# A change to a kernel

A Trainium2 kernel in Tile. Each change is traced through the code before it is run; then its result is given, and at the end why.

## The inputs

From the reference program:

~~~python
D_MODEL = 1024
BATCH = 1
SEQ = 512
DEPTH = 1
GRID_W = 64
CTX_LEN = 256
EPS = 1e-6
MLA_HEADS = 4
MLA_Q_LORA = 256
MLA_KV_LORA = 128
MLA_NOPE = 128
MLA_ROPE = 64
MLA_V = 128
MLA_WIDTH = MLA_HEADS * MLA_V
ROPE_BASE = 10000.0
ATTN_BLOCK = 128
HG_HEADS = 4
HG_K = 128
HG_V = 64
HG_WIDTH = HG_HEADS * HG_V
HG_CHUNK = 64
FN_GROUPS = 4
FN_GROUP_DIM = 64
FN_WIDTH = FN_GROUPS * FN_GROUP_DIM
MIX_WIDTH = MLA_WIDTH + HG_WIDTH + FN_WIDTH
FFN_HIDDEN = -(-8 * D_MODEL // (3 * 256)) * 256
O_CQ = 0
O_CKV = O_CQ + MLA_Q_LORA
O_KR = O_CKV + MLA_KV_LORA
O_HQ = O_KR + MLA_ROPE
O_HFF = O_HQ + HG_HEADS * HG_K
O_HFB = O_HFF + HG_HEADS * HG_K
O_HI = O_HFB + HG_HEADS * HG_K
O_HG = O_HI + HG_WIDTH
O_FN = O_HG + HG_WIDTH
IN_WIDTH = O_FN + FN_WIDTH
DEPTH_2 = 2
D_FF = 4 * D_MODEL
NORM_EPS = 1e-6
N_EVEN = (DEPTH_2 + 1) // 2
N_ODD = DEPTH_2 // 2
GDN_HEADS = 8
GDN_HEAD_DIM = 64
GDN_WIDTH = GDN_HEADS * GDN_HEAD_DIM
GDN_CONV = 4
GDN_CHUNK = 64
SC_CONV = 3
NSA_HEADS = 16
def setup_inputs(seed=0):
    out = dict(first_inputs(seed))
    for name, value in second_inputs(seed + 1).items():
        if name != "x":
            out[name + "_2"] = value
    return out
def setup_inputs(seed=0):
    import zlib
    import numpy as np
    out = dict(_drawn_inputs(seed))
    spreads = {}
    factors = {'norm1_g': 4.46,
     'q_norm_g': 8.0,
     'kv_norm_g': 8.0,
     'hg_norm_g': 7.572,
     'mix_norm_2': 38.477,
     'mlp_norm_2': 200.0,
     'final_norm_2': 190.141,
     'ev_o_norm_2': 200.0,
     'od_cmp_pos_2': 200.0,
     'norm2_g': 8.0,
     'od_cmp_k_w1_2': 23.272,
     'od_cmp_k_w2_2': 23.176,
     'od_w_in_2': 8.0,
     'od_cmp_v_w1_2': 8.0,
     'od_cmp_v_w2_2': 8.0,
     'od_w_out_2': 8.0}
    for name, (base, spread) in spreads.items():
        noise = np.random.default_rng([zlib.crc32(name.encode()), seed]).standard_normal(out[name].shape)
        drawn = base * np.exp(spread * noise) if base else spread * noise
        out[name] = jnp.asarray(drawn.astype(out[name].dtype))
    for name, factor in factors.items():
        out[name] = (out[name] * factor).astype(out[name].dtype)
    return out
~~~

## The kernel

This version passes the check below. Parts that the changes do not touch are left out, as marked.

~~~python
import math
from contextlib import ExitStack
from itertools import islice
import concourse.bass as bass
import concourse.tile as tile
from concourse import mybir
F32 = mybir.dt.float32
F32R = mybir.dt.float32r
U32 = mybir.dt.uint32
I32 = mybir.dt.int32
AF = mybir.ActivationFunctionType
OP = mybir.AluOpType
# ... lines 13 to 45 left out
class Body:
    def __init__(self, tc, I, O, dbg=None, stop=None):
# ... lines 48 to 50 left out
        self.done = set()
# ... lines 52 to 59 left out
    def t(self, tag, shape, dtype=F32, name=None):
        return self.pools[tag].tile(list(shape), dtype, name=name or tag, tag=tag)
# ... lines 62 to 71 left out
    def split(self, hi, lo, src):
        self.nc.scalar.copy(hi, src)
        self.nc.vector.tensor_tensor(lo, src, hi.bitcast(F32), OP.subtract)
# ... lines 75 to 78 left out
    def wsplit(self, raw, kt, eng=None, keep=False):
        n = raw.shape[1]
        if keep:
            t = self.t("s", [128, 2, n], F32R, name="wkeep")
            hi, lo = t[:, 0], t[:, 1]
        else:
            hi = self.phi.tile([128, n], F32R, name="whi", tag="whi")
            lo = self.plo.tile([128, n], F32R, name="wlo", tag="wlo")
        self.nc.scalar.copy(hi, raw)
        (eng or self.nc.vector).tensor_tensor(lo, raw, hi.bitcast(F32), OP.subtract)
        return hi.rearrange("p (k w) -> p k w", k=kt), lo.rearrange("p (k w) -> p k w", k=kt)
    def wload(self, name, idx, kt, w, eng=None, keep=False):
        return self.wsplit(*self.wraw(name, idx, kt, w), eng, keep)
    def wplan(self, items, n=1):
        self.todo = iter(items)
        self.ahead = [self.wraw(*next(self.todo)) for _ in range(n)]
    def wnext(self, eng=None, keep=False):
        cur = self.ahead.pop(0)
        if not self.ahead:
            self.ahead = [self.wraw(*i) for i in islice(self.todo, 1)]
        return self.wsplit(*cur, eng, keep)
    def mm3(self, out, ahi, alo, bhi, blo, start, stop):
        mm = self.nc.tensor.matmul
        mm(out, ahi, bhi, start=start, stop=False)
        mm(out, alo, bhi, start=False, stop=False)
        mm(out, ahi, blo, start=False, stop=stop)
    def fmg(self, out, W, c0, cn, h, cols=slice(None), k0=0, last=True):
        wh, wl = W
        kt = wh.shape[1]
        for k in range(kt):
            self.mm3(out, wh[:, k, c0:c0 + cn], wl[:, k, c0:c0 + cn], h[0](k0 + k)[:, cols], h[1](k0 + k)[:, cols],
                     k0 + k == 0, last and k == kt - 1)
            yield
    def fm(self, *a, **k):
        for _ in self.fmg(*a, **k):
            pass
    def weave(self, heavy, lights):
        n, self.lights, self.done = 0, [[0, g] for g in lights], set()
        def due(e, force=False):
            return e[0] in self.done if isinstance(e[0], str) else force or e[0] <= n
# ... lines 119 to 129 left out
        with self.tc.manual_schedule(engines={mybir.EngineType.PE}):
            for need in heavy:
# ... lines 132 to 135 left out
                while need and need not in self.done:
# ... lines 137 to 142 left out
    def tmg(self, out, W, h, rows, cols=slice(None), k0=0, last=True):
        wh, wl = W
        kt = wh.shape[1]
        for k in range(kt):
            self.mm3(out, h[0](k0 + k)[:, rows], h[1](k0 + k)[:, rows], wh[:, k, cols], wl[:, k, cols],
# ... lines 148 to 150 left out
    def parts(self, hi, lo, n):
        return [lambda k: hi[k // n][:, k % n], lambda k: lo[k // n][:, k % n]]
# ... lines 153 to 161 left out
    def rsq_sm(self, ss, n, w):
        t = self.prs.tile([128, 3, 8], F32, name="rs", tag="rs")
# ... lines 164 to 187 left out
    def run(self):
        with ExitStack() as es:
# ... lines 190 to 196 left out
            self.prs = self.pool("rs", 2)
# ... lines 198 to 232 left out
    def mods(self):
# ... lines 234 to 239 left out
        self.mod1, self.mod2 = [self.mod_turn(pm[i], 1 + i) for i in range(2)]
# ... lines 241 to 252 left out
    def start(self):
# ... lines 254 to 284 left out
        self.wplan(self.block1_weights(), 2)
        raw.append(mod_load(1))
# ... lines 287 to 307 left out
        nc.vector.tensor_tensor(e, lb, lb, OP.subtract)
# ... lines 309 to 313 left out
        nc.vector.tensor_tensor(self.lb[:, 0], e, e, OP.subtract)
# ... lines 315 to 317 left out
        G, B = [self.p1.tile([128, 8, 2], F32, name=n) for n in ("G1", "B1")]
        bm = self.vcol("b_mod").rearrange("p (j k) -> p j k", k=8)
        def turn(h):
# ... lines 321 to 328 left out
            for j, t in enumerate((B, G)):
                nc.vector.tensor_tensor(t[:, ks], pt[:, 0, j], bm[:, j, ks, None].to_broadcast([128, 4, 2]), OP.add)
                nc.vector.tensor_tensor(t[:, ks], t[:, ks], pt[:, 1, j], OP.add)
            for i in range(2):
                nc.vector.scalar_tensor_tensor(G[:, ks, i], G[:, ks, i], 1.0, self.vcol("n1")[:, ks], op0=OP.add, op1=OP.mult)
        def modulate(i, ks, src, h):
            for k in ks:
                x, g, b = src(k), G[:, k, i:i + 1], B[:, k, i:i + 1]
                nc.scalar.activation(h[0](k), x, AF.Identity, scale=g, bias=b)
                nc.vector.tensor_scalar(x, x, g, b, op0=OP.mult, op1=OP.add)
                (nc.gpsimd if i or k > 4 and k % 2 else nc.vector).tensor_tensor(h[1](k), x, h[0](k).bitcast(F32), OP.subtract)
        def tokens():
            yield 2
            yield from norm(lambda k: xt[k // 4][:, k % 4], 512, nc.vector, 0)
            self.done.add("xn")
        def conditions():
            for h in range(2):
                yield from mod_half(pm[h], raw[h], 4 - 2 * h)
                yield from turn(h)
                if h == 0 and "xn" not in self.done:
                    yield "xn"
                modulate(0, range(4 * h, 4 * h + 4), lambda k: xt[k // 4][:, k % 4], self.hx)
                self.done.add(f"h{h}")
# ... lines 352 to 355 left out
            self.done.add("hc")
# ... lines 357 to 367 left out
    def block1_in(self, rest):
# ... lines 369 to 372 left out
        def gates(d):
            F, FC = self.t("s", [128, 4, 4, 128], name="F"), self.t("fc", [128, 2, 4, 128])
            n = 2 - d
            for m0 in range(0, 4, n):
                ms = range(m0, m0 + n)
                W, z = {}, {}
                for m in ms:
                    W[m], z[m] = self.wnext(), self.bank(name="z")
                    yield from self.fmg(z[m], W[m], 0, 128, self.hx)
                if m0 + d == 0:
                    yield "hc"
                for m in ms:
                    zc = self.bank(name="zc", tag="b" if d else f"hb{m % 2}")[:, :256]
                    yield from self.fmg(zc, W[m], 0, 128, self.hc)
                    self.gate(d, m, z[m], F, zc, FC)
            self.spawn(self.hg_direction(d, F, FC))
        def project(evac):
            z = self.bank(name="z")
            yield from self.fmg(z, self.wnext(), 0, 128, self.hx)
            evac(z)
        def token_major(ts, evac):
            W = [self.wnext() for i in range(2)]
            for t in ts:
# ... lines 396 to 400 left out
        def heavy():
            self.Q = self.t("s", [128, 4, 4, 128], name="Q")
            z = [self.bank(name="z") for _ in range(2)] + [self.bank(name="z", tag=f"hb{i}") for i in range(2)]
            for i in range(2):
                yield f"h{i}"
                W = [self.wnext(None if i else nc.gpsimd) for _ in range(2)]
                for m in range(4):
                    yield from self.fmg(z[m], W[m // 2], m % 2 * 128, 128, self.hx, k0=4 * i, last=i == 1)
# ... lines 409 to 419 left out
            for m in range(2):
                W = self.wnext()
                z = self.bank2(name="z")
                yield from self.fmg(z[:, :512], W, 0, 128, self.hx)
                yield from self.fmg(z[:, 512:768], W, 0, 128, self.hc)
# ... lines 425 to 479 left out
    def hg_direction(self, d, F4, FC):
# ... lines 481 to 510 left out
        def score(l):
            if l < 5:
                yield from within(l, a3)
            elif l == 5:
                ps = self.bank((128, 16, 32), name="sc", tag=f"hb{d}")
                for sb in ((0, 2), (1, 3))[d]:
                    rs, rt = slice(32 * sb, 32 * sb + 32), slice(32 * (sb ^ 1), 32 * (sb ^ 1) + 32)
                    for i in range(16):
                        nc.tensor.matmul(ps[rs, i], k3[:, i, rs], a3[:, i, rt], start=True, stop=True)
                    nc.scalar.copy(S5[rs], ps[rs])
                    yield 1
                yield 5
            else:
                rt = slice(64 - 64 * d, 128 - 64 * d)
                S6.append(self.t(f"hp{d}", [128, 16, 64], name="S6"))
# ... lines 526 to 534 left out
        for c in order:
# ... lines 536 to 541 left out
            for sb in ((0, 2), (1, 3))[d]:
                rs, rt = slice(32 * sb, 32 * sb + 32), slice(32 * (sb ^ 1), 32 * (sb ^ 1) + 32)
                nc.scalar.copy(ST[rs, :, rt], S5[rs, cc])
# ... lines 545 to 564 left out
        self.done.add(f"d{d}")
    def hg_read(self):
# ... lines 567 to 569 left out
        ps = self.bank2(name="rs").rearrange("p (i t) -> p i t", i=2)
# ... lines 571 to 575 left out
        for pr in range(2):
            o = self.oacc[pr]
            n = self.rsq_sm(self.by_token(ps[:, pr], lambda k: sq[pr], sel=self.bones[:, 0:128:64]), 64, 8)
            r.append(n.rearrange("p (t h) -> p t h", h=2))
# ... lines 580 to 587 left out
        self.done.add("hg")
    def fourier(self):
        AB = [[], []]
        for x in range(2):
            t = self.t("s", [128, 2, 2, 512], F32R, name="AB")
            for i in range(2):
                AB[i].append(t[:, i])
            ps = [self.bank(name="ab") for _ in range(2)]
            for kk in range(2):
                ch, cl = self.wnext()
                for f in range(2):
                    fs = slice(f * 128, f * 128 + 128)
                    for k in range(2):
                        self.mm3(ps[f], self.zf[0][:, 2 * kk + k, fs], self.zf[1][:, 2 * kk + k, fs], ch[:, k], cl[:, k],
# ... lines 602 to 605 left out
        ch, cl = self.wnext()
        M = self.t("s", [128, 2, 2, 512], F32R, name="mx")
        M = [M[:, 0], M[:, 1]]
        for f in range(2):
            ps = self.bank(name="mix")
            for x in range(2):
                self.mm3(ps, ch[:, x], cl[:, x], AB[0][x][:, f], AB[1][x][:, f], x == 0, x == 1)
                yield
            self.split(M[0][:, f], M[1][:, f], ps)
        W = self.wnext()
        cat = self.t("s", [128, 2, 2, 512], F32R, name="cat")
        self.cat_fn = [cat[:, 0], cat[:, 1]]
        for m in range(2):
            ps = self.bank(name="fn")
            yield from self.fmg(ps, W, m * 128, 128, [lambda k: M[0][:, k], lambda k: M[1][:, k]])
            self.split(self.cat_fn[0][:, m], self.cat_fn[1][:, m], ps)
    def rope(self, x, cos, sin, swap, n=512):
        nc = self.nc
        y = self.t("w", [128, n], name="rs")
# ... lines 625 to 628 left out
    def mla_prepare(self):
# ... lines 630 to 645 left out
        nc.scalar.activation(sq, self.cq[:, 0:2], AF.Square)
        yield 3
        r = self.bank2(name="ss")[:, :512]
        q = self.rsq_sm(self.by_token(r, lambda k: sq[:, k], 2), 256, 4)
        yield 6
        self.spread(r, q, self.t("w", [128, 512], name="D"))
        qn = self.t("s", [128, 2, 2, 512], F32R, name="qn")
        for k in range(2):
            t = self.cq[:, 2 + k]
            nc.vector.scalar_tensor_tensor(t, self.cq[:, k], self.vcol("qn", k), r, op0=OP.mult, op1=OP.mult)
            self.split(qn[:, 0, k], qn[:, 1, k], t)
        self.rope(self.kr[:, :512], cos, sin, swap)
        KS = self.t("s", [128, 2, 768], F32R, name="KS")
        KS = [KS[:, 0], KS[:, 1]]
        self.split(KS[0], KS[1], self.kr)
        q = [lambda k: qn[:, 0, k], lambda k: qn[:, 1, k]]
        W = self.wload("w_uqr", 0, 2, 256)
        QS = self.t("s", [128, 4, 512], F32R, name="QS")
        for pr in range(2):
            yield 5
            ps = self.bank2(name="qp")[:, :512]
            self.fm(ps, W, pr * 128, 128, q)
            t = self.t("w", [128, 512], name="qpe")
            nc.scalar.copy(t, ps)
            self.rope(t, cos, sin, swap)
            for i in range(2):
                a, b = slice(64 * i, 64 * i + 64), slice(64 - 64 * i, 128 - 64 * i)
                x = QS[:, 2 * pr + i]
                nc.scalar.copy(x[a], t[a])
                nc.vector.tensor_tensor(x[b], t[a], x[a].bitcast(F32), OP.subtract)
        self.kvn, self.qn, self.KS, self.QS = kvn, q, KS, QS
    def mla(self):
        nc = self.nc
        kvn, q = self.kvn, self.qn
        mV = [self.t("s2", [128, 3, 512], name="mV") for _ in range(2)]
        self.mV = lambda j, h: mV[j // 3][:, j % 3, h * 128:(h + 1) * 128]
        self.K, self.cat_at = [], []
        acc = self.t("o", [128, 512], name="acc")
        self.G2 = self.pc.tile([128, 8], F32, name="G2")
        self.halves = [slice(0, 256), slice(256, 512)]
        kv = [lambda k: kvn[:, 0:1].rearrange("p a t -> p (a t)"), lambda k: kvn[:, 1:2].rearrange("p a t -> p (a t)")]
        def head(h, WN):
            K = self.t("s", [128, 2, 768], F32R, name="KN")
            for c in (slice(0, 512), slice(512, 768)):
                ps = self.bank(name="kn")[:, :c.stop - c.start]
                yield from self.fmg(ps, self.W, h * 128, 128, kv, cols=c)
                self.split(K[:, 0, c], K[:, 1, c], ps)
            ps = self.bank(name="qn")
            if h % 2 == 0:
                self.QN = self.t("s", [128, 2, 2, 512], F32R, name="QN")
            QN = self.QN[:, h % 2]
            yield from self.fmg(ps, WN, h * 128, 128, q)
            self.split(QN[:, 0], QN[:, 1], ps)
            self.K.append((K, QN))
            self.done.add(f"K{h}")
        def out(i, q, c, W, ts=slice(0, 512), first=False):
            for m in range(2 * q, 2 * q + 2):
                z, x = (self.bank2 if i else self.bank)(name="z")[:, ts], self.x(m)[:, ts]
                yield from self.fmg(z, W, m % 2 * 128, 128, c, cols=ts)
                nc.vector.scalar_tensor_tensor(x, z, self.mod1[:, m, 0:1], x, op0=OP.mult, op1=OP.add)
                if i:
                    self.sumsq(acc[:, ts], x, m - 2 * q if first else 1)
        def heavy():
            self.W = W = self.wload("w_ukv", 0, 1, 1024)
            WN = self.wload("w_uqn", 0, 2, 512)
            yield from head(0, WN)
            for t in range(6):
                ps = self.bank(name="v")
                wh, wl = W
                self.mm3(ps, kv[0](0)[:, t * 128:t * 128 + 128], kv[1](0)[:, t * 128:t * 128 + 128], wh[:, 0, 512:], wl[:, 0, 512:], True, True)
                yield
                nc.scalar.copy(mV[t // 3][:, t % 3], ps)
            self.done.add("mV")
            yield from head(1, WN)
            yield "S0"
            yield from head(2, WN)
            yield "S1"
            yield from head(3, WN)
            xT = [self.t("s", [128, 4, 512], name="xT") for _ in range(2)]
            for k in range(4):
# ... lines 726 to 741 stand in the diff
                    self.spawn(self.block1_norm(ts))
        self.acc = acc
        self.weave(heavy(), [self.hg_read(), self.mla_units()])
    def mla_units(self):
        nc = self.nc
        scale = 1.0 / math.sqrt(192.0)
        units, S, P, PT = [(h, qt) for h in range(4) for qt in range(4)], {}, {}, {}
        def scores(n):
            h, qt = units[n]
            (K, QN), KS, QS = self.K[h], self.KS, self.QS[:, h]
            t = slice(qt * 128, qt * 128 + 128)
            S[n] = s = self.bank2(name="S")
            for c in (slice(0, 512), slice(512, 768)):
                self.mm3(s[:, c], QN[:, 0, t], QN[:, 1, t], K[:, 0, c], K[:, 1, c], True, False)
                for j in range(2):
                    nc.tensor.matmul(s[:, c], QS[:, t], KS[j][:, c], start=False, stop=j == 1)
            m = self.sm([128, 4], name="mx")
            nc.vector.reduce_max(m[:, 0:1], s[:, :768], AX.X)
            nc.vector.tensor_scalar(m[:, 1:2], m[:, 0:1], -scale, None, op0=OP.mult)
            P[n] = p = self.t("hp0", [128, 768], name="P")
            nc.scalar.activation(p, s[:, :768], AF.Exp, bias=m[:, 1:2], scale=scale, accum_out=m[:, 2:3])
            nc.vector.reciprocal(m[:, 3:4], m[:, 2:3])
            nc.vector.tensor_scalar(p, p, m[:, 3:4], None, op0=OP.mult)
        def turn(n):
            pt, p = S[n].rearrange("p (j t) -> p j t", j=8), P.pop(n)
            for j in range(6):
                nc.tensor.transpose(pt[:, j], p[:, j * 128:(j + 1) * 128], self.ident)
            PT[n] = self.t("hp1", [128, 6, 128], name="PTs")
            (nc.scalar.copy if n % 2 else nc.vector.tensor_copy)(PT[n], pt[:, :6])
        def values(n):
            h, qt = units[n]
            if (h % 2, qt) == (0, 0):
                cat = self.t("s", [128, 2, 2, 512], F32R, name="cat")
                self.cat_at.append([cat[:, 0], cat[:, 1]])
            o, p, t = S.pop(n).rearrange("p (j t) -> p j t", j=8)[:, 7], PT.pop(n), slice(qt * 128, qt * 128 + 128)
            for j in range(6):
                nc.tensor.matmul(o, self.mV(j, h), p[:, j], start=j == 0, stop=j == 5)
            hi, lo = self.cat_at[-1]
            self.split(hi[:, h % 2, t], lo[:, h % 2, t], o)
        for n in range(-1, len(units) + 1):
            if n + 1 < len(units):
                h, qt = units[n + 1]
                if qt == 0 and f"K{h}" not in self.done:
                    yield f"K{h}"
                if n == 1:
                    yield "hg"
                scores(n + 1)
                if qt == 3:
                    self.done.add(f"S{h}")
                yield 1
            if n >= 1:
                if "mV" not in self.done:
                    yield "mV"
                values(n - 1)
                yield 1
            if 0 <= n < len(units):
                turn(n)
                yield 1
        self.done.add("at")
    def block1_norm(self, ts):
        nc = self.nc
        yield 9
        ps = self.bank(name="ss")
        r = self.rsq_sm(self.by_token(ps, lambda k: self.acc[:, ts]), D, 2)
        G = self.G2
        if ts.start == 0:
            nc.vector.scalar_tensor_tensor(G, self.mod2[:, 0:8, 0], 1.0, self.vcol("n2"), op0=OP.add, op1=OP.mult)
# ... lines 809 to 821 stand in the diff
    def sumsq(self, acc, x, k, scale=1.0, eng=None):
        if k == 0:
            self.nc.scalar.activation(acc, x, AF.Square, scale=scale)
        else:
            sq = self.t("w", list(x.shape), name="sq")
            self.nc.scalar.activation(sq, x, AF.Square, scale=scale)
            (eng or (self.nc.gpsimd if k < 7 else self.nc.vector)).tensor_tensor(acc, acc, sq, OP.add)
    def mlp(self, groups, hidden, down, evac, first=None):
        def up(js, first=None):
            hid = [self.t("s", [128, 4, 512], F32R, "hid") for _ in range(2)]
            if first:
                first(hid)
            else:
                for i, j in enumerate(js):
                    hidden(j, hid[0][:, i], hid[1][:, i])
            return hid
        def go_down(c, hid):
            for q in range(4):
                W = self.wload(*down(c, q), 256)
                for m in range(2):
                    z = self.bank(name="z")
                    self.fm(z, W, m * 128, 128, [lambda k: hid[0][:, k], lambda k: hid[1][:, k]])
                    evac(2 * q + m, z, last=c == len(groups) - 1)
        prev = up(groups[0], first)
        for c in range(1, len(groups)):
            cur = up(groups[c])
            go_down(c - 1, prev)
            prev = cur
        go_down(len(groups) - 1, prev)
    def gains(self, g):
        self.hgain, self.h = g, self.h_tiles()
    def prenorm(self, k, acc):
        nc = self.nc
        x, g = self.x(k), self.hgain[:, k:k + 1]
        nc.scalar.activation(self.h[0](k), x, AF.Copy, scale=g)
        nc.vector.scalar_tensor_tensor(self.h[1](k), x, g, self.h[0](k).bitcast(F32), op0=OP.mult, op1=OP.subtract)
        for a, s in acc:
            self.sumsq(a, x, k, 1.0 if s is None else s[:, k:k + 1])
    def nt(self, name):
        return self.pn.tile([128, 512], F32, name=name, tag=name)
    @property
    def rB(self):
        for _ in self.rB_steps():
            pass
        return self._rB
    def rB_steps(self):
        if callable(self._rB):
            yield from self._rB()
    def norm_of(self, acc):
        def f():
            ps = self.bank(name="ss", tag="pt" if "pt" in self.pools else "b")
            self.rt = self.rsq(self.by_token(ps, lambda k: acc), D, *[self.pn.tile([128, 4], F32, name=n, tag=n) for n in ("r4v", "r4", "r4a")])
            yield 5
            self._rB = self.spread_sb(ps, self.rt, "rB")
            self.done.add("rB")
        self._rB = f
    def spread_sb(self, ps, r, name):
        self.spread(ps, r, self.nt("rv"))
        t = self.nt(name)
        self.nc.scalar.copy(t, ps)
        return t
    def ffn1(self):
        nc = self.nc
        self.psum(b=2, c=4, ss=2)
        acc = [self.nt("acc"), self.nt("rv")]
        g = self.pc.tile([128, 8], F32, name="G3")
        nc.vector.tensor_tensor(g, self.vcol("fng"), self.vcol("mixn")[:, :8], OP.mult)
        groups = [[20, 21]] + [list(range(i, i + 4)) for i in range(0, 20, 4)]
        def hidden(j, hi, lo):
            z = [self.bank(name="gu", tag="c") for _ in range(2)]
            for i in range(2):
                self.fm(z[i], self.wload("w_gu", 2 * j + i, 8, 128), 0, 128, self.h)
            gated(z, hi, lo)
        def gated(z, hi, lo):
            t = self.t("w", [128, 512], name="ga")
            nc.scalar.activation(t, z[0], AF.Silu)
            nc.vector.tensor_tensor(t, t, z[1], OP.mult)
            self.split(hi, lo, t)
        def evac(m, z, last):
            nc.vector.scalar_tensor_tensor(self.x(m), z, self.mod2[:, 8 + m, 0:1], self.x(m), op0=OP.mult, op1=OP.add)
            if last:
                if m == 0:
                    self.gains(g)
                self.debug("x_b", self.x(m), lambda o: o[:, m])
# ... lines 906 to 919 stand in the diff
        self.mlp(groups, hidden, lambda c, q: ("w_down", 4 * c - 4 + q, 4) if c else ("w_down_t", q, 2), evac, first)
        def f():
            ps = self.bank(name="ss", tag="g")
            s0, s1 = self.by_token(ps, lambda k: acc[0]), self.by_token(ps[:, 4:], lambda k: acc[1])
            r = self.rsq_sm(s0, D, 4)
            v = self.sm([128, 4])
            nc.vector.tensor_tensor(v, r, r, OP.mult)
            nc.vector.tensor_tensor(v, v, s1, OP.mult)
            rB = self.rsq_sm(v, D, 4)
            nc.vector.tensor_tensor(rB, rB, r, OP.mult)
            yield 8
            self._rB = self.spread_sb(ps, rB, "rB")
            self.done.add("rB")
            yield "f2"
            ps = self.bank(name="rs", tag="g")
            self.spread(ps, r, self.t("w", [128, 512], name="rv"))
            rx = self.nt("acc")
            nc.scalar.copy(rx, ps)
            for k in range(8):
                nc.vector.scalar_tensor_tensor(self.x(k), self.x(k), self.vcol("fng", k), rx, op0=OP.mult, op1=OP.mult)
        self._rB = f
    def gdn(self):
        nc = self.nc
        self.tags(cv=2, p=8, t2=5, l=5, S=1)
        self.psum(b=2, g=3, sc=2, lv=1)
        self.pv = self.pool("vv", 1)
        cst2 = self.sv(NCST2, "cst2")
        nc.sync.dma_start(cst2, self.I["cst2"])
        self.c = lambda n: cst2[:, CST2[n][0]:CST2[n][0] + CST2[n][1]]
        self.wq, self.half, self.ke, self.cb, self.cat = [], [], [], [], []
        def heavy():
            yield from self.front_first()
            for n in "z0 z1 f1 z2 f2 z3 f3 s0 s1 s2 s3".split():
                yield from {"f": self.front, "z": self.silu_z, "s": self.short_conv}[n[0]](int(n[1]))
            self.done.add("h")
            yield "r0"
            self.cats = [lambda k, i=i: (self.cb[i] if k < 4 else self.cat[i])[:, k % 4] for i in range(2)]
            yield from self.mix_part("ev_out", self.cats)
        self.weave(heavy(), [self.gdn_gates(), self.gdn_chain(0), self.gdn_chain(1)])
        for j in range(4):
            self.debug("y_a", self.cat[0][:, j].bitcast(F32), lambda o: o[:, j])
            self.debug("y_b", self.cb[0][:, j].bitcast(F32), lambda o: o[:, j])
        self.mix_out(lambda m: ("ev_out2", m // 2, 2, 256), [lambda k, i=i: self.cat[i][:, 2 + k] for i in range(2)], 0, 2)
    def gdn_chain(self, hf):
        yield f"f{2 * hf + 1}"
        yield 4
        if hf:
            yield "w0"
        yield from self.inverse(hf)
        if hf:
            yield "c0"
        yield from self.scan(hf)
        self.done.add(f"c{hf}")
        yield from self.readout(hf)
        self.done.add(f"r{hf}")
    def mix_part(self, w, c, kt=6, eng=None):
        for m in range(8):
            z = self.bank(name="z")
            yield from self.fmg(z, self.wload(w, m, kt, 128, eng), 0, 128, c)
            self.nc.vector.tensor_tensor(self.x(m), self.x(m), z, OP.add)
    def mix_out(self, w, c, layer, n=1):
        nc = self.nc
        acc = self.nt("acc")
        for m in range(8):
            if m % n == 0:
                W = self.wload(*w(m))
            z = self.bank(name="z")
            self.fm(z, W, m % n * 128, 128, c)
            nc.vector.tensor_tensor(self.x(m), self.x(m), z, OP.add)
            self.debug(f"x2m_{layer}", self.x(m), lambda o: o[:, m])
            if m == 0:
                self.gains(self.vcol("mlpn")[:, 8 * layer:8 * layer + 8])
            self.prenorm(m, [(acc, None)])
        self.norm_of(acc)
    def sv(self, n, name):
        return self.pv.tile([128, n], F32, name=name, tag=name)
    def narrow(self, name, w, out, tag="b"):
        nc = self.nc
        raw = self.praw.tile([128, 8, w], F32, name="raw", tag="raw")
        nc.sync.dma_start(raw, self.I[name][0].rearrange("p (k w) -> p k w", k=8))
        W = self.phi.tile([128, 8, 2, w], F32R, name="whi", tag="whi")
# ... lines 1001 to 1016 left out
    def gdn_gates(self):
# ... lines 1018 to 1059 left out
        nc.vector.tensor_tensor(dl, pg[:, 1], gc, OP.subtract)
# ... lines 1061 to 1068 left out
        self.done.add("gates")
# ... lines 1070 to 1074 left out
    def spawn(self, g):
        self.lights.append([0, g])
    def front_first(self):
        z = []
        for i in range(3):
            z.append(self.bank(name="z", tag="sc" if i == 2 else "b"))
            yield from self.fmg(z[i], self.wload("w_ev", i, 8, 128), 0, 128, self.h)
# ... lines 1082 to 1085 left out
    def front(self, p):
        z = []
        for i in range(3):
            z.append(self.bank(name="z"))
            yield from self.fmg(z[i], self.wload("w_ev", 3 * p + i, 8, 128), 0, 128, self.h)
# ... lines 1091 to 1096 left out
    def front_tap(self, p, i, z):
# ... lines 1098 to 1107 left out
        self.fh.append(y)
    def front_heads(self, p, fm):
# ... lines 1110 to 1114 left out
        if pr == 0:
            self.wq.append(self.t("s", [128, 2, 4, 2, 128], name="WQ"))
            self.half.append([self.t("p", [128, 2, 512], name=n) for n in ("kn", "vb", "MT", "AT")])
# ... lines 1118 to 1130 left out
        for i in range(2):
            pt = turn(fm[i])
            raw.append(self.t("t2", [128, 512], name="raw"))
# ... lines 1134 to 1153 left out
        for src in (kn, kb, qs):
            T.append(self.t("t2", [128, 512], name="T"))
# ... lines 1156 to 1168 left out
        nc.vector.tensor_tensor(dec, R, gca, OP.subtract)
# ... lines 1170 to 1184 left out
        self.done.add(f"f{p}")
    def inverse(self, hf):
# ... lines 1187 to 1197 left out
        nc.vector.tensor_tensor(Y, bc(self.c("eye32")), Y, OP.subtract)
        f = lambda a: a.rearrange("p s i -> p (s i)")
        yield 4
        for l in range(1, 5):
# ... lines 1202 to 1204 left out
            for lhs, rhs in ((ML, X), (V, Y)):
# ... lines 1206 to 1214 left out
                else:
                    nc.vector.tensor_tensor(Y, Y, ps, OP.subtract)
# ... lines 1217 to 1241 left out
        self.ke.append([X.rearrange("p s i -> p (s i)"), V.rearrange("p s i -> p (s i)")])
    def scan(self, hf):
# ... lines 1244 to 1251 left out
        for pr in range(2):
# ... lines 1253 to 1257 left out
            ke.append(e)
# ... lines 1259 to 1268 left out
        self.done.add(f"w{hf}")
# ... lines 1270 to 1280 left out
        for c in range(8):
            t, par = c // 2, c % 2
            r = pars[par]
            if c:
# ... lines 1285 to 1287 left out
                nc.vector.tensor_tensor(U[r, :, t], U[r, :, t], w[r], OP.subtract)
# ... lines 1289 to 1311 left out
    def silu_z(self, p):
# ... lines 1313 to 1316 left out
        yield from self.fmg(z, self.wload("w_ev", 12 + p, 8, 128), 0, 128, self.h)
# ... lines 1318 to 1345 left out
    def short_conv(self, j):
# ... lines 1347 to 1352 left out
        for i in range(3):
            z.append(self.bank(name="z"))
            yield from self.fmg(z[i], self.wload("w_ev", 16 + 3 * j + i, 8, 128), 0, 128, self.h)
# ... lines 1356 to 1367 left out
    def mlp2(self, layer, finish):
        nc = self.nc
        def hidden(j, hi, lo):
            W = self.wload("w_up", 32 * layer + j, 8, 128)
# ... lines 1372 to 1376 left out
            self.split(hi, lo, t)
# ... lines 1378 to 1383 left out
    def mlp0(self):
        self.psum(b=2, c=5)
        acc = []
        def finish(m):
            self.debug("x2_1", self.x(m), lambda o: o[:, m])
            if m == 0:
                acc.append(self.nt("acc"))
# ... lines 1391 to 1394 left out
    def mlp1(self):
# ... lines 1396 to 1399 left out
        def finish(m):
            x = self.x(m)
            if m == 0:
                acc.append(self.nt("acc"))
# ... lines 1404 to 1421 left out
    def nsa(self):
# ... lines 1423 to 1439 left out
        def project(p):
            self.X1[p] = yield from self.nsa_proj(p, 1.0, "q")
            self.done.add(f"x{p}")
            self.Q1[p] = self.nsa_query(self.X1[p])
            self.done.add(f"q{p}")
        def heavy():
# ... lines 1446 to 1459 left out
            self.done.add("h")
# ... lines 1461 to 1464 left out
            for m in range(8):
                if m % 2 == 0:
                    W = self.wload("od_out2", m // 2, 2, 256, nc.gpsimd)
                z = self.bank(name="z")
                yield from self.fmg(z, W, m % 2 * 128, 128, c)
# ... lines 1470 to 1474 left out
    def nsa_first(self):
        nc = self.nc
        z = [self.bank(name="z", tag=t) for t in "bbSS"]
        for i in range(4):
            yield from self.fmg(z[i], self.wload("w_od", 8 + i, 8, 128), 0, 128, self.h)
# ... lines 1480 to 1490 left out
        self.done.add("X")
    def nsa_v(self, i):
        W = [self.wload("w_nv", 2 * i + j, 4, 256) for j in range(2)]
        for t in range(4):
# ... lines 1495 to 1501 left out
            self.done.add(f"v{i}{t}")
    def nsa_k(self, half, i):
# ... lines 1504 to 1507 left out
        for a in range(2):
            K = self.KS[2 * half + a]
            r, o = slice(64 * a, 64 * a + 64), slice(64 - 64 * a, 128 - 64 * a)
            hi, lo = K[:, 0, i], K[:, 1, i]
            nc.scalar.copy(hi[r], t[r])
            nc.scalar.copy(hi[o], t[r])
            nc.vector.tensor_tensor(lo[r], t[r], hi[r].bitcast(F32), OP.subtract)
            nc.vector.tensor_copy(lo[o], lo[r].bitcast(F32))
        self.done.add(f"k{half}{i}")
    def nsa_blocks(self, g):
# ... lines 1518 to 1522 left out
        self.done.add(f"b{g}")
    def nsa_units(self):
# ... lines 1525 to 1546 left out
        def values(n):
# ... lines 1548 to 1558 left out
            if last:
# ... lines 1560 to 1569 left out
                if qt == 3:
                    self.cat.append(c)
                    self.done.add(f"cat{2 * g + j}")
        yield "v11"
        n, lag = 0, 2
        for m in range(-4, len(V) + lag):
            if 0 <= m < len(V):
                turn(m)
            if m >= lag:
                g = V[m - lag][0]
                for x in [f"b{g}", "v13"] + ["h"] * (g == 2):
                    if x not in self.done:
                        yield x
                values(m - lag)
            while n < len(S) and (m >= -2 and n <= need[min(m + 2, len(V) - 1)] or n < 1.1 * (m + 6) and sum(e > m for e in ends[:n]) < 6):
                g, j = S[n][:2]
                for x in (f"k{g // 2}1", f"q{2 * g + j}"):
                    if x not in self.done:
# ... lines 1588 to 1591 left out
    def nsa_proj(self, blk, r, tag, bank="b"):
        W = self.wload("w_od", blk, 8, 128, self.nc.gpsimd)
        z = self.bank(name="z", tag=bank)
        yield from self.fmg(z, W, 0, 128, self.h)
# ... lines 1596 to 1606 left out
    def nsa_query(self, x):
# ... lines 1608 to 1610 left out
        for a in range(2):
# ... lines 1612 to 1614 left out
            nc.vector.tensor_tensor(q[o], t[r], q[r].bitcast(F32), OP.subtract)
            Q.append(q)
        return Q
    def nsa_gates(self):
        nc = self.nc
        yield 10
        G = self.sv(192, "G").rearrange("p (t c) -> p t c", t=4)
        yield from self.narrow("w_gl", 64, G, "pt")
        nc.scalar.activation(G, G, AF.Sigmoid)
        self.G = G.rearrange("p t (h b) -> p t h b", b=3)
        self.done.add("gates")
    def compress(self, X):
# ... lines 1627 to 1635 left out
        for i in range(2):
# ... lines 1637 to 1653 left out
            if i == 0:
# ... lines 1655 to 1659 left out
                self.done.add("cmp0")
# ... lines 1661 to 1668 left out
        self.done.add("cmp")
    def nsa_compressed(self, g, cur):
# ... lines 1671 to 1689 left out
        nc.vector.tensor_tensor(t4(m[:, 3]), t4(m[:, 2]), self.G[:, :, 4 * g:4 * g + 4, 0], OP.mult)
# ... lines 1691 to 1700 left out
    def nsa_scores(self, g, j, qt, br, heads, P):
# ... lines 1702 to 1713 left out
        for x in range(w):
            nc.scalar.activation(p[:, x, :n], S[:, x, :n], AF.Exp, bias=m[:, 0, x:x + 1], accum_out=m[:, 1, x:x + 1])
        nc.vector.reciprocal(m[:, 1, :w], m[:, 1, :w])
        v = lambda q: m[:, q, :w].rearrange("p (i a) -> p i a", i=nb)
        G = self.G[:, qt, h + heads[0]:h + heads[-1] + 1, 1 + br[0]:2 + br[-1]].rearrange("p a i -> p i a")
        nc.vector.tensor_tensor(v(1), v(1), G, OP.mult)
# ... lines 1720 to 1724 left out
def _blocks(np, W, order=None, kt=8, w=256):
    W = np.asarray(W)
    if order is not None:
        W = W[:, order]
    K, N = W.shape
    out = []
    for k0 in range(0, K, kt * 128):
        for n0 in range(0, N, w):
            out.append(W[k0:k0 + kt * 128, n0:n0 + w].reshape(kt, 128, w).transpose(1, 0, 2).reshape(128, kt * w))
# ... lines 1734 to 1790 left out
def arrays(inp):
# ... lines 1792 to 1835 left out
    w = g("w_out")[0]
    A["w_out"] = np.concatenate([_blocks(np, w[512:], kt=4), _blocks(np, w[:512], kt=4)])
    gu = np.arange(2 * FF1).reshape(2, -1, 128).transpose(1, 0, 2).ravel()
    A["w_gu"] = _blocks(np, g("w_gate_up")[0], gu, w=128)
# ... lines 1840 to 1874 left out
~~~

## The check

Each version is built for the chip and then run in the instruction-level simulator with its race detector on. The run must end, and the outputs must be finite and agree with the reference within bounds. A version can fail by a data race, a semaphore race, a deadlock, NaN or inf, wrong values, a read of memory that it has not written, or a refusal by the build. The simulator fills memory that was never written with NaN and refuses most reads of bytes that still belong to an earlier tile. Tile gives a tile its slot at its first write; tiles of one tag take their slots in the order in which the code first writes them, while other ready work may be reordered; a deadlock over slots is found when the kernel is built. The race detector takes semaphore waits and drains, with what follows from them, as order. Queue order serves between TensorE's matmuls and transposes, except in the row-tile case below; on another engine it does not order a compute instruction's write after an earlier compute instruction's read, whatever the distance. It also counts as data races, when nothing orders them, two engines on one PSUM bank and 32-partition quadrant, reads included; two matmuls from different row tiles of one tiling mode into one bank and quadrant; and two Pool instructions in which different Q7 cores both read or both write the same 16 partitions, the cores being counted from each operand's start partition. A wait on an engine's compute instruction covers its earlier compute instructions. Most reads of SBUF or PSUM bytes last written under another tensor's name are refused, padding included.

## Change 1, to the kernel above

~~~diff
--- before.py
+++ after.py
@@ -726,16 +726,18 @@
                 nc.sync.dma_start(xT[k // 2][:, 2 * (k % 2):2 * (k % 2) + 2], self.I["xT"][:, 2 * k:2 * k + 2])
             self.x = lambda k: xT[k // 4][:, k % 4]
             yield "hg"
-            self.wplan([("w_out", i, 4, 256) for i in range(8)])
+            self.wplan([("w_out", i, 4, 256) for i in range(8)] + [("w_gu", i, 8, 128) for i in range(40, 44)])
             for q in range(4):
                 yield from out(0, q, [lambda k, i=i: (self.cat_hg, self.cat_fn)[k // 2][i][:, k % 2] for i in range(2)], self.wnext())
             yield "at"
             at = [lambda k, i=i: self.cat_at[k // 2][i][:, k % 2] for i in range(2)]
-            Ws = {}
+            Ws, self.Wg = {}, []
             for ts, qs in zip(self.halves, ((0, 1, 2, 3), (2, 3, 0, 1))):
                 for q in qs:
                     if q not in Ws:
                         Ws[q] = self.wnext(keep=q < 2)
+                    if ts.start:
+                        self.Wg.append(self.wnext(nc.gpsimd if len(self.Wg) % 2 else None, keep=len(self.Wg) < 2))
                     yield from out(1, q, at, Ws[q], ts, q == qs[0])
                 if ts.start == 0:
                     self.h = self.h_tiles()
@@ -809,13 +811,17 @@
         yield 11
         rs = ps[:, 256:]
         self.spread(rs, r, self.t("w", [128, 256], name="D"))
-        for k in range(8):
-            t = self.t("w", [128, 256], name="ht")
-            b = self.mod1[:, 8 + k, 0:1]
-            hi, lo = [h(k)[:, ts] for h in self.h]
-            nc.vector.scalar_tensor_tensor(t, self.x(k)[:, ts], G[:, k:k + 1], rs, op0=OP.mult, op1=OP.mult)
-            nc.scalar.activation(hi, t, AF.Identity, bias=b)
-            nc.vector.scalar_tensor_tensor(lo, t, b, hi.bitcast(F32), op0=OP.add, op1=OP.subtract)
+        pin, b = self.tc.keep_in_program_order, lambda k: self.mod1[:, 8 + k, 0:1]
+        t = {}
+        for k in range(9):
+            if k < 8:
+                t[k] = self.t("w", [128, 256], name="ht")
+                pin(nc.vector.scalar_tensor_tensor(t[k], self.x(k)[:, ts], G[:, k:k + 1], rs, op0=OP.mult, op1=OP.mult))
+                pin(nc.scalar.activation(self.h[0](k)[:, ts], t[k], AF.Identity, bias=b(k)))
+            if k:
+                hi, lo = [h(k - 1)[:, ts] for h in self.h]
+                pin(nc.vector.scalar_tensor_tensor(lo, t[k - 1], b(k - 1), hi.bitcast(F32), op0=OP.add, op1=OP.subtract))
+        self.done.add("h")
     def h_tiles(self):
         t = [[self.t("s", [128, 4, 512], F32R, "h") for _ in range(2)] for _ in range(2)]
         return self.parts(*t, 4)
@@ -906,14 +912,16 @@
                 self.prenorm(m, [(acc[0], None), (acc[1], self.vcol("fng"))])
         def first(hid):
             z = [[self.bank(name="gu", tag="c") for _ in range(2)] for _ in range(2)]
-            W = {}
             def heavy():
                 for ts, js in zip(self.halves, ((0, 1), (1, 0))):
+                    if ts.start:
+                        yield "h"
                     for a in js:
-                        for i in range(2):
-                            if (a, i) not in W:
-                                W[a, i] = self.wload("w_gu", 2 * groups[0][a] + i, 8, 128, keep=a == 0)
-                            yield from self.fmg(z[a][i][:, ts], W[a, i], 0, 128, self.h, cols=ts)
+                        for k in range(8):
+                            for i in range(2):
+                                wh, wl = self.Wg[2 * a + i]
+                                self.mm3(z[a][i][:, ts], wh[:, k], wl[:, k], self.h[0](k)[:, ts], self.h[1](k)[:, ts], k == 0, k == 7)
+                            yield
             self.weave(heavy(), [self.block1_norm(self.halves[1])])
             for a in (1, 0):
                 gated(z[a], hid[0][:, a], hid[1][:, a])
~~~

### Trace

1. The diff, hunk by hunk.
   - `mla.heavy`: the plan grows from 8 to 12 raw blocks. `self.Wg` gets four splits, two in tag `s` (keep) and two in `whi`/`wlo`, and two of the low parts move to Pool.
   - `block1_norm`: the loop over k is skewed by one, so two `ht` tiles of tag `w` live at once. Its instructions are pinned, and `h` is added to `done`.
   - `ffn1.first`: the loads go away and `self.Wg[2*a+i]` is read instead. The k loop is outside the i loop, with one yield per k, and `yield "h"` comes before the second half.

2. Do the planned weights come out in the right order? `wplan` starts with `ahead=[w_out 0]`. Each `wnext` pops one raw and fetches the next. The first stage takes w_out 0..3. With `ts.start==0`, q=0..3 take w_out 4..7, with q=0,1 kept. The pop of w_out 7 fetches w_gu 40. In the second half every q is already in `Ws`, so the four calls take 40, 41, 42, 43. At the last pop `islice` yields nothing and `ahead` stays empty. The old index was `2 * groups[0][a] + i` with `groups[0]=[20,21]`: (0,0)=40, (0,1)=41, (1,0)=42, (1,1)=43. `2*a+i` gives the same blocks.

3. Shapes. w_out is 4x256=1024 columns and w_gu is 8x128=1024. The keep tile `[128,2,1024]` F32R is 8 KiB, the size of `[128,4,512]`. After `rearrange`, `wh[:, k]` is [128,128], the moving operand is [128,256] and the output is 256 fp32 columns. These agree.

4. Do the `whi`/`wlo` slots of `Ws[2]`, `Ws[3]` get overwritten early? Both are held across the halves, so at least two slots exist. In the second half the order is: Wg0 (keep), out q=2; Wg1 (keep), out q=3; Wg2 (`whi`), out q=0; Wg3 (`whi`), out q=1. With exactly two slots, Wg2 needs the slot of `Ws[2]`, whose last matmuls were written two steps earlier. Wg3 needs that of `Ws[3]`, read last by q=3. Neither wait looks forward along the PE order. q=0,1 read the kept `s` tiles.

5. After that, Wg2 and Wg3 must survive until `first`. The next users of the `whi` tag printed are the `wload` calls of `up(groups[1])`, written after `first` has emitted its matmuls. `self.psum(b=2, c=4, ss=2)` rebuilds PSUM. The code between `mla` and `ffn1` in `run` is left out.

6. Pool splits: the `lo` subtraction reads `raw` and `hi` and writes `lo`, all SBUF, all from partition 0. Each core keeps to its own 16 partitions. `wnext(nc.gpsimd)` is an existing form of the call, and no PSUM operand is involved.

7. Does tag `s` run out? In the second half the live tiles are xT 2, `cat_at` 2, kept `Ws` 2, kept `Wg` 2 and h 4, making 12; before it was 10. Other places: `mlp` holds xT 2, h 4, prev hid 2 and cur hid 2, so 10. Late heads hold at least K2, K3, QN, KS, QS, qn, cat_fn, one cat and xT 2, plus what `cat_hg` and `kvn` use, so 10 to 12. The slot count stands in left-out lines. If it were below 12, the h writes of `block1_norm` would wait while its `ss` bank stays held, and that could close a cycle with PE order. This remains open.

8. `block1_norm` by hand. k=0: write t0, then activation into hi(0). k=1: write t1, activation, then lo(0) from t0 and hi(0). k=4: write t4, hi(4), lo(3). k=8: only lo(7). So lo is written for 0..7 once each, with `b(k-1)` and `hi` of the same k-1. Arithmetic is unchanged: (t+b)-hi. The STT that reads `rs` has one PSUM tensor input; x is SBUF, and G is a [128,1] scalar.

9. Can the pins cycle with tag `w`? t(k+1) is first written after lo(k-1), the last reader of t(k-1). Two slots suffice: t2 needs t0 free, and lo(0) precedes t2 in the pinned order. `D` is used earlier by `spread`, and earlier `sq` tiles depend on nothing pinned later. With one slot t1 would wait for lo(0), pinned behind it. The count is left out, but in `ffn1.f` and `rope` the tag carries work of many stages, so one slot is unlikely. Data dependencies between ScalarE and VectorE are still tracked by Tile; the pins only restrict reordering.

10. Does `first` read the second half of h before it is written? The yields fell from 32 to 16 for half 0, while `block1_norm` becomes due at 10 and then 11 later, at 21. Without a guard, matmuls on `ts=256:512` would be emitted at n=16, before the writes. The guard is `if ts.start: yield "h"`. `weave` resets `self.done` to an empty set, so the `h` left by the first `block1_norm` in the earlier weave does not satisfy it. `while need and need not in self.done` drives the light until `self.done.add("h")`, emitted after lo(7). Its `ss` bank is tag `b`, apart from the four `c` banks, so forcing it needs nothing heavy holds.

11. PSUM accumulation. For a=0 the issue order is z00 k0, z01 k0, z00 k1 and so on, with `start` only on k=0's first matmul. The Trainium skill (PSUM page) says a first matmul clears the bits of the whole 2 KiB bank over the written quadrants. z00 and z01 are separate `c` tiles, each one bank, so neither clears the other. In half 1, `start` clears bits in a bank whose columns 0:256 are already finished at k=7; bits are cleared, data stay. All matmuls use full K=128, so no row tiles differ. Order over a is 0,1 then 1,0, with both groups of one a closed before the next a.

12. Removed: the `W` dictionary in `first`; nothing printed after it reads it. The consumers `gated(z[a], ...)` are unchanged and read after the weave.

13. Weighing: indices, shapes, accumulation groups and read order all close. The riskiest new access is the second-half read of `self.h`, closed by `yield "h"` with the reset `done`. What is left is slot capacity of tag `s` (12 live) and `w`, which the printed lines cannot decide and which would show as a deadlock at build. The forecast is a pass.

Verdict before the run: it passes the check (chance of passing: 77 in 100).

### Result

The version passed the check.

## Why change 1 passed

A near version read memory that it had not written, or went out of bounds:

~~~text
RuntimeError: Attempt to read data for sbuf tensor h_4293 (id: 351) accessed memory that's potentially conflicting with
  - QS_3099 (line 61, 
~~~

From that version to this one:

~~~diff
--- before.py
+++ after.py
@@ -822,4 +822,5 @@
                 hi, lo = [h(k - 1)[:, ts] for h in self.h]
                 pin(nc.vector.scalar_tensor_tensor(lo, t[k - 1], b(k - 1), hi.bitcast(F32), op0=OP.add, op1=OP.subtract))
+        self.done.add("h")
     def h_tiles(self):
         t = [[self.t("s", [128, 4, 512], F32R, "h") for _ in range(2)] for _ in range(2)]
@@ -914,4 +915,6 @@
             def heavy():
                 for ts, js in zip(self.halves, ((0, 1), (1, 0))):
+                    if ts.start:
+                        yield "h"
                     for a in js:
                         for k in range(8):
~~~

The easiest place to break is the second half of `self.h` in `first`. `block1_norm(self.halves[1])` writes those columns as a light woven beside the matmuls that read them. The old loop yielded 2 x 2 x 8 = 32 times before the second half. The new one yields 2 x 8 = 16 times, while the light carries `yield 9` and `yield 11`. The old spacing likely protected the reads, since `due` compares with `n`; the rest of `weave` is left out.

Now `if ts.start: yield "h"` holds the heavy stream, and `self.done.add("h")` stands after `lo` of k = 7. `weave` starts with `set()`, so the first half's `h` cannot open the gate.

The near version lacks exactly these lines. Its message refuses a read of `h_4293` whose bytes potentially conflict with `QS_3099`. Both names are `[.., 4, 512]` F32R tiles of tag `s`, so the slot likely still held QS data where `h` was unwritten. The deciding rule comes from the check's text and the message: most reads of SBUF or PSUM bytes last written under another tensor's name are refused, this one among them. A dependency tracker can only order a read after a write already emitted, so emission order decides here.

On a chip. No chip run of this version is shown, and a pass in the simulator leaves that open.

The trace in hindsight. The forecast was right. Step 10 decided it: it counted 32 yields against 16, named the unguarded read, and closed it with `yield "h"`, the reset set and the final `add`. The pass settles the slot doubts of steps 7 and 9: tags `s` and `w` had room enough for a build without deadlock, though the slot counts stay unprinted. It also settles for the simulator the `whi` reuse of step 4. Steps 4, 5, 7 and 9 leaned on left-out pool sizes or on the unseen part of `run`; the due count of 21 and the driving of the light in step 10 leaned on the left-out body of `weave`.

To carry over. When a change cuts the yields of a stream woven beside the writer of its operands, check that a named gate, set after the writer's last write and cleared before this weave, precedes the first dependent read.
